# A change to a kernel

A Trainium2 kernel in raw Bass. Each change is traced through the code before it is run; then its result is given, and at the end why.

## The inputs

From the reference program:

~~~python
D_MODEL = 1024
BATCH = 1
SEQ = 512
DEPTH = 1
HEAD_DIM = D_MODEL // 16
RET_HEADS = 8
NSA_HEADS = 8
NSA_KV_GROUPS = 2
HEADS_PER_GROUP = NSA_HEADS // NSA_KV_GROUPS
RET_WIDTH = RET_HEADS * HEAD_DIM
NSA_WIDTH = NSA_HEADS * HEAD_DIM
MIX_WIDTH = RET_WIDTH + NSA_WIDTH
KV_WIDTH = NSA_KV_GROUPS * HEAD_DIM
RET_CHUNK = 128
RET_ROPE_BASE = 10000.0
NSA_ROPE_BASE = 500000.0
ROPE_DIM = HEAD_DIM // 4
CMP_BLOCK = 32
CMP_STRIDE = 16
CMP_HIDDEN = 256
SLC_BLOCK = 64
SLC_TOPK = 16
WINDOW = 512
NSA_QBLK = 64
NEG = -1e30
BIG = 1e9
EPS = 1e-6
SPLITS = (RET_WIDTH, RET_WIDTH, RET_WIDTH, RET_WIDTH, NSA_WIDTH, 6 * KV_WIDTH, 3 * NSA_HEADS, NSA_WIDTH)
PROJ_WIDTH = sum(SPLITS)
CHUNK = 64
HEAD_DIM_2 = 64
H_SB = 8
H_CH = 8
W_SB = H_SB * HEAD_DIM_2
W_CH = H_CH * HEAD_DIM_2
MIX_WIDTH_2 = W_SB + W_CH
LOOKBACK = 8
BAND = (LOOKBACK + 1) * CHUNK
REL_CLIP = 128
Q_BLOCK = 128
D_FF = 2816
PLE_DIM = 256
NEG_INF = -1e30
_drawn_inputs = setup_inputs
def setup_inputs(seed=0):
    out = dict(first_inputs(seed))
    for name, value in second_inputs(seed + 1).items():
        if name != "x":
            out[name + "_2"] = value
    return out
def setup_inputs(seed=0):
    import zlib
    import numpy as np
    out = dict(_drawn_inputs(seed))
    spreads = {}
    factors = {'g_post': 2.729,
     'cmp_pe_k': 8.0,
     'cmp_w1_k': 2.773,
     'cmp_w2_k': 2.838,
     'cmp_pe_v': 4.865,
     'rel_bias_2': 8.0,
     'g_ffn2_pre_2': 2.855,
     'g_ffn2_post_2': 4.161}
    for name, (base, spread) in spreads.items():
        noise = np.random.default_rng([zlib.crc32(name.encode()), seed]).standard_normal(out[name].shape)
        drawn = base * np.exp(spread * noise) if base else spread * noise
        out[name] = __import__('jax').numpy.asarray(drawn.astype(out[name].dtype))
    for name, factor in factors.items():
        out[name] = (out[name] * factor).astype(out[name].dtype)
    return out
~~~

## The kernel

This version passes the check below. Parts that the changes do not touch are left out, as marked.

~~~python
from contextlib import ExitStack
import numpy as np
import concourse.bass as bass
from concourse import mybir
P = 128
SEQ = 512
DM = 1024
KT = DM // P
TT = SEQ // P
HD = 64
NH = 8
FF = 2816
# ... lines 13 to 23 left out
EXP_LN_SET, SQRT_SET, SILU_SET = 6, 3, 18
# ... lines 25 to 32 left out
N_DENSE = 218
# ... lines 34 to 36 left out
OUT_BANK = (2, 3, 0, 1, 7, 5, 2, 3, 0, 1, 2, 3, 0, 1, 2, 3)
HALF = SEQ // 2
ADA = 24
ADA_GATES = ((16, 4), (20, 4))
FIRST = 6
# ... lines 42 to 48 stand in the diff
def build(nc, a):
    with ExitStack() as ctx:
        base = nc.sbuf_base
        base = (base + 63) // 64 * 64
        KB = 1024
        OFF_X = base
        OFF_U = OFF_X + 16 * KB
# ... lines 56 to 58 left out
        OFF_T = OFF_H + 96 * KB
# ... lines 60 to 64 left out
        UH = at("UH", OFF_U, [P, KT, SEQ], F32R)
# ... lines 66 to 68 left out
        RAW = at("RAW", OFF_RAW, [P, SLOTS, 1024])
        WH = at("WH", OFF_WH, [P, SLOTS, 1024], F32R)
        WL = at("WL", OFF_RAW, [P, SLOTS, 1024], F32R)
# ... lines 72 to 75 left out
        WADA = hb("WADA", 0, [P, ADA, DM])
# ... lines 77 to 94 left out
        KPH, KPL = hb("KPH", 48, [P, 4, P], F32R), hb("KPL", 50, [P, 4, P], F32R)
# ... lines 96 to 113 left out
        KEPT_AT = {"p1": (64, 72, 80, 88), "p2": (16, 24, 64, 72, 80, 32, 40, 88), "p6": ("w0", "w1", 64, 72, 0, 32, 40, 8),
                   "pg": (88, 64, 16, 24, 48, 56, 72, 80)}
        KEPT = {kb: (hb(f"KEPT_H{kb}", kb, [P, 1024], F32R), hb(f"KEPT_L{kb}", kb + 4, [P, 1024], F32R))
                for kb in (0, 8, 16, 24, 32, 40, 48, 56, 64, 72, 80, 88)}
        for n in range(2):
            KEPT[f"w{n}"] = tuple(at(f"KEPT_W{n}{part}", OFF_WH + (2 * n + part) * 4 * KB, [P, 1024], F32R) for part in range(2))
# ... lines 120 to 124 left out
        T = [at(f"T{n}", OFF_T + n * 2 * KB, [P, SEQ]) for n in range(12)]
# ... lines 126 to 129 left out
        POSI = at("POSI", OFF_T + 11 * 2 * KB, [P, SEQ], I32)
        SQ = at("SQ", OFF_U + 16 * KB, [P, 4, SEQ])
        CROW = at("CROW", OFF_T + 4 * 2 * KB, [P, DM])
# ... lines 133 to 141 left out
        CONST = small("CONST", [P, 5, P])
        IDENT, SWAP, ONES, CENTER, HEAD_ONES = (CONST[:, n, :] for n in range(5))
# ... lines 144 to 147 left out
        COLS = small("COLS", [P, 4])
# ... lines 149 to 152 left out
        DOTS = small("DOTS", [P, ADA])
# ... lines 154 to 158 left out
        NMAX = small("NMAX", [P, 8])
        SUMS = small("SUMS", [P, 8])
        RECS = small("RECS", [P, 8])
        assert top[0] <= nc.sbuf_usable_end, (top[0], nc.sbuf_usable_end)
        V_BADA, V_GPRE, V_GPOST = 0, 24, 32
# ... lines 164 to 170 stand in the diff
        pair_here = [sem(f"pair_here{k}") for k in range(KT)]
        c_here, vecs_here = sem("c_here"), sem("vecs_here")
        const_here, tabs_here, x_here, x_rest, pos_here = sem("const_here"), sem("tabs_here"), sem("x_here"), sem("x_rest"), sem("pos_here")
        x_again, w1_here, w1_rest, decay_here, w2_here = sem("x_again"), sem("w1_here"), sem("w1_rest"), sem("decay_here"), sem("w2_here")
        bias_here, bias_rest, x_saved, ple_here, out_done = sem("bias_here"), sem("bias_rest"), sem("x_saved"), sem("ple_here"), sem("out_done")
        w_hi, w_lo, mm = sem("w_hi"), sem("w_lo"), sem("mm")
        class Chain:
            def __init__(self, eng, name):
                self.eng, self.sem, self.n = eng, sem(name), 0
            def done(self, ins):
                self.n += 1
                ins.then_inc(self.sem, 1)
                self.eng.wait_ge(self.sem, self.n)
# ... lines 184 to 186 left out
            def mark(self, ins):
                self.n += 1
                ins.then_inc(self.sem, 1)
                return ins
        def wait(eng, s, value):
            if value > 0:
                eng.wait_ge(*((s.sem, s.base + value) if isinstance(s, Event) else (s, value)))
        uses, last = {}, {}
        def use(phase, index, bank, event, value):
            uses[phase, index] = (bank, last.get(bank))
            last[bank] = (event, value)
        def plan_banks():
            n, gates = 0, 0
            for d in range(32):
                bank = n if d < 8 else n % 4
                if P1_KIND[d] == ROT:
                    use("p1", d, bank, E["q_mul"], P1_ROT[d] + 1)
                elif P1_KIND[d] == GATE:
                    gates += 1
                    use("p1", d, bank, E["gates"], gates)
                elif P1_KIND[d] == CMP:
                    use("p1", d, bank, E["k_flat"], 8 * (d - 20 + 1))
                n += P1_KIND[d] != TOK
            for first, up, down, t, n0 in (("p2", "f1", "d1", 0, 0), ("p6", "f2", "d2", 4, FT)):
# ... lines 211 to 218 left out
                for m in range(8):
                    use(down, m, DOWN_BANK[m], E["y_copy"], 8 * (t + 3) + SECOND_HALF.index(m) + 1)
# ... lines 221 to 228 left out
        E = {n: Event(n) for n in (
            "silu_c converted ada_dot gain_cols x_sq angle sines x_stats x_scaled u_t u_hi u_lo "
            "y_copy y_sq y_sum y_st y_ln y_rstd y_t x_new nu_hi nu_lo n_sq n_sum n_st n_ln n_rstd half "
            "q_mul q_swap q_rot q_hi q_lo v_hi v_lo k_flat gates "
            "ret_s ret_p ret_hi ret_lo ret_pv gn_x gn_c gn_sq gn_g gn_v gn_ln gn_std gn_m gn_hi gn_lo "
            "cmp_h cmp_silu cmp_dup cmp_kv cmp_kh cmp_kl cmp_bd cmp_st cmp_sc cmp_s cmp_sub cmp_exp cmp_p cmp_t cmp_tc "
# ... lines 235 to 248 left out
        R_BANK = [B[3], B[4], B[5], B[6]]
# ... lines 250 to 307 left out
        def pair_rows(h):
            return slice(64 * (h % 2), 64 * (h % 2) + 64)
        def nsa_unit(h, kind, i):
            g, j, L = h // 4, h % 4, (i + 1) * P
            rows, cols = slice(64 * g, 64 * g + 64), slice(i * P, (i + 1) * P)
            o = slice(kind * P + g * HD, kind * P + (g + 1) * HD)
            return {"h": h, "i": i, "L": L, "q": (QNH[rows, j, cols], QNL[rows, j, cols]),
# ... lines 315 to 317 left out
        def band_unit(h, i):
            L = (i + 1) * P
            rows, cols = slice(64 * (h % 2), 64 * (h % 2) + 64), slice(i * P, (i + 1) * P)
            o = slice(h * HD, (h + 1) * HD)
            return {"h": h, "i": i, "L": L, "q": (QBH[rows, h // 2, cols], QBL[rows, h // 2, cols]),
# ... lines 323 to 330 left out
        def _(sp):
            def load(d, slot):
                for d0 in (D_D1, D_D2):
                    if d0 <= d < d0 + 24:
                        part, m = divmod(d - d0, 8)
                        w = TAIL if part == 2 else 1024
                        sp.dma_start(RAW[:, slot, 0:w], a["stream"][d0 + 3 * m + part, :, 0:w]).then_inc(raw_here[slot], 16)
                        return
                source = {8: d + 4, 12: d - 4}.get(d // 4 * 4, d)
                sp.dma_start(RAW[:, slot, :], a["stream"][source]).then_inc(raw_here[slot], 16)
            def load_pair(k):
                sp.dma_start(WADA[:, k:k + KT + 1:KT, :],
                             a["w_ada"][0:2 * DM].rearrange("(s m p) k -> m p s k", s=2, p=P)[k]).then_inc(pair_here[k], 16)
            def load_gates(n):
# ... lines 345 to 370 stand in the diff
                    sp.wait_ge(mm, d - SLOTS + 1)
                load(d, d % SLOTS)
            for t in (8, 9):
                for k in range(KT):
                    wait(sp, E["x_new"], 8 * t + k + 1)
                    sp.dma_start(a["out"][k * P:(k + 1) * P, cols_of(t)], X[:, k, cols_of(t)]).then_inc(out_done, 16)
            sp.wait_ge(out_done, 16 * 2 * KT)
        @block.gpsimd
        def _(pool):
            def fetch(dst, src, s):
                pool.dma_start(dst, src).then_inc(s, 16)
# ... lines 382 to 390 stand in the diff
            wait(pool, E["u_t"], KT)
            fetch(DECAY[:, :, :], a["decay"], decay_here)
            def scale_weights(units, tag, between=lambda n: None):
                for n, x in enumerate(units):
# ... lines 395 to 402 left out
            pool.wait_ge(mm, D_P2)
# ... lines 404 to 477 left out
            pool.wait_ge(mm, D_P5 + 21)
            for h in range(2, 4):
                fetch(BIAS[h][:, :], a["bias"][:, h, :], bias_rest)
            def band_between(n):
                if n == 2:
                    pool.wait_ge(mm, D_P6)
# ... lines 484 to 499 left out
            pool.wait_ge(mm, D_D2)
# ... lines 501 to 506 left out
        def _(act):
            chain = Chain(act, "act_chain")
            def f(out, in_, func, **kw):
                return nc.scalar.activation(out, in_, func, **kw)
            def table_set(which):
                nc.scalar.add_instruction(mybir.InstLoadActFuncSet(
                    name=nc.get_next_instruction_name(), engine=mybir.EngineType.Activation, ins=[], outs=[],
                    act_func_set_id=which))
            def hi_of_weights(d):
                act.wait_ge(raw_here[d % SLOTS], 16 * (d // SLOTS + 1))
                if d in PHASE_OF:
                    phase, m = PHASE_OF[d]
                    hi = kept_weights(phase, m)[0]
                    if phase in ("d1", "d2"):
                        act.wait_ge(mm, d - m - (8 if m < 5 else 0))
                    f(hi[:, :], RAW[:, d % SLOTS, 0:hi.shape[1]], ACT.Copy).then_inc(w_hi, 1)
                else:
                    f(WH[:, d % SLOTS, :], RAW[:, d % SLOTS, :], ACT.Copy).then_inc(w_hi, 1)
# ... lines 525 to 528 left out
            def y_out(t, n, bank, Y, m=None):
                m = n if m is None else m
                y_square(t, n, bank[:, cols_of(t)])
                E["y_copy"].mark(f(Y[:, m, cols_of(t)], bank[:, cols_of(t)], ACT.Copy))
# ... lines 533 to 542 left out
            def next_hi(t, k, scale):
                h = cols_of(t)
                wait(act, E["x_new"], 8 * t + k + 1)
                if scale is None:
                    E["nu_hi"].mark(f(UH[:, k, h], X[:, k, h], ACT.Copy))
                    return
                E["nu_hi"].mark(f(UH[:, k, h], X[:, k, h], ACT.Copy, scale=scale[:, k:k + 1]))
                c = t
                if k >= 2:
# ... lines 552 to 562 stand in the diff
            for dst, src, here in ((VECS[:, :], a["vecs"], vecs_here),
                                   (ONES, a["const"][:, 2, :], vecs_here),
                                   (COLS[:, :], a["cols"], pos_here),
# ... lines 566 to 581 stand in the diff
            def u_high(k):
                wait(act, E["u_t"], k + 1)
                E["u_hi"].mark(f(UH[:, k, :], X[:, k, :], ACT.Copy))
# ... lines 585 to 591 stand in the diff
                                     (T[0][:, 0:4 * P], a["tri_mask"])):
                        act.dma_start(dst, src).then_inc(const_here, 16)
            wait(act, E["angle"], 1)
            wait(act, E["converted"], 2)
            act.wait_ge(tabs_here, 16 * 3)
            E["sines"].mark(f(T[1][:, :], T[8][:, :], ACT.Sin))
# ... lines 598 to 604 stand in the diff
                    wait(act, E["q_rot"], r + 1)
                    dst, scale = ROT_HI[r]
                    E["q_hi"].mark(f(dst, T[10][:, :], ACT.Copy, scale=scale))
                if d == 14:
                    wait(act, E["angle"], 2)
# ... lines 610 to 612 left out
                act.wait_ge(mm, d + 1)
                kind = P1_KIND[d]
                bank = B[uses["p1", d][0]] if kind != TOK else None
                if kind == ROT:
                    wait(act, E["q_rot"], P1_ROT[d] - 3)
                    for q in range(4):
                        here, other = slice(32 * q, 32 * q + 32), slice(32 * (q ^ 1), 32 * (q ^ 1) + 32)
                        ins = f(Q_RING[P1_ROT[d] % 4][here, :], bank[other, :], ACT.Copy)
                    E["q_swap"].mark(ins)
                elif kind == GATE:
                    E["gates"].mark(f(RG[:, d // 16, d % 4, :], bank[:, :], ACT.Silu))
                elif kind == TOK and d % 4 == 3:
                    for t in range(TT):
                        if d < 16:
                            E["v_hi"].mark(f(VRH[:, t, :], B[4 + t][:, :], ACT.Copy))
                        else:
                            f(GLS[:, t, :], B[4 + t][:, 256:280], ACT.Sigmoid)
                            E["v_hi"].mark(f(VNH[:, t, :], B[4 + t][:, 0:256], ACT.Copy))
            def gn_x(p):
                wait(act, E["gn_c"], p)
                for s in range(2):
                    wait(act, E["ret_pv"], 8 * p + 7 + s)
                    E["gn_x"].mark(f(T[10][pair_rows(s), :], B[s][0:HD, :], ACT.Copy))
# ... lines 636 to 644 left out
            def gn_hi(p):
                wait(act, E["gn_m"], p + 1)
                E["gn_hi"].mark(f(MRH[:, p, :], GM[:, p, :], ACT.Copy))
            for m in range(18):
                if 1 <= m < 17:
                    L = SEQ - P * ((m - 1) % 4)
                    for s in range(2):
# ... lines 652 to 654 left out
                        E["ret_hi"].mark(f(AH[:, u % 4, 0:L], R_RING[u % 4][:, 0:L], ACT.Copy))
                if m == 13:
                    wait(act, E["cmp_h"], 1)
                    E["cmp_silu"].mark(f(HIDT[:, :, :, :], B[7][:, 0:256].rearrange("p (a b n) -> p a b n", a=2, b=2)[:, :, :, 0:62], ACT.Silu))
# ... lines 659 to 667 left out
            def softmax_pairs(units, tag, ahead):
                N = len(units) // 2
                for m in range(N + 6):
# ... lines 671 to 678 left out
                    if m < N:
                        for s in range(2):
                            u = 2 * m + s
                            L, S = units[u]["L"], S_RING[u % 8]
# ... lines 683 to 730 left out
            def project_out(phase, d0, t, scale, up):
# ... lines 732 to 740 left out
                for m in range(8):
                    act.wait_ge(mm, d0 + m + 1)
# ... lines 743 to 751 left out
            def mlp_up(d0, n0, t, scale):
# ... lines 753 to 758 left out
                for j in range(4):
                    if j >= 2:
                        hi_of_weights(d0 + j + 2)
                    if j % 2 == 0:
                        act.wait_ge(f_g, n0 + j // 2 + 1)
                        f(T[2 + j // 2][:, :], T[j // 2][:, :], ACT.Silu).then_inc(f_s, 1)
                    else:
                        act.wait_ge(f_h, n0 + j // 2 + 1)
                        f(HH[:, j // 2, :], T[5][:, :], ACT.Copy).then_inc(f_hh, 1)
                c4 = d0 // 4
                with act.Fori(1, 11) as i:
                    for j in range(4):
                        nxt = (j + 2) % 4
                        act.wait_ge(raw_here[nxt], i * 16 + 16 * (c4 + 1 + (j >= 2)))
                        f(WH[:, nxt, :], RAW[:, nxt, :], ACT.Copy).then_inc(w_hi, 1)
                        if j % 2 == 0:
                            act.wait_ge(f_g, i * 2 + (n0 + j // 2 + 1))
                            f(T[2 + j // 2][:, :], T[j // 2][:, :], ACT.Silu).then_inc(f_s, 1)
                        else:
                            act.wait_ge(f_h, i * 2 + (n0 + j // 2 + 1))
                            f(HH[:, i * 2 + j // 2, :], T[5][:, :], ACT.Copy).then_inc(f_hh, 1)
            def mlp_down(d0, t, scale):
# ... lines 781 to 793 left out
                for n, m in enumerate(SECOND_HALF):
                    act.wait_ge(mm, d0 + 16 + n + 1)
# ... lines 796 to 818 left out
            def sb_weights(u):
                L = sb_len(u)
# ... lines 821 to 823 left out
            def sb_weights_hi(u):
                L = sb_len(u)
# ... lines 826 to 836 left out
            def head_out(tag, h, Y, done, count):
                p = h // 2
                wait(act, done, count)
# ... lines 840 to 853 left out
            def stick_breaking(n):
                for v, (due, t, bank, (VH, VL), closes) in enumerate(V_TILES):
                    if due == n:
                        if closes:
                            act.wait_ge(mm, D_P5 + 12 if v < 4 else D_P6)
# ... lines 859 to 903 left out
            for m in range(KT + 2):
                if m < KT:
                    if m % 4 == 3:
                        act.wait_ge(mm, D_PP + m // 4 + 1)
                    else:
                        wait(act, E["pp"], m - m // 4 + 1)
                    E["ep"].mark(f(EP[:, m, :], B[uses["pp", m][0]][:, :], ACT.Copy))
# ... lines 911 to 916 left out
            for n in range(17):
# ... lines 918 to 921 left out
                if n < 16:
# ... lines 923 to 925 left out
                    else:
                        act.wait_ge(mm, D_PG + m + 1)
# ... lines 928 to 931 left out
                if n == 9:
                    table_set(EXP_LN_SET)
                    y_rms(8)
            table_set(EXP_LN_SET)
            y_rms(9)
        @block.vector
        def _(dve):
            chain = Chain(dve, "dve_chain")
            v = nc.vector
            tt, ts, stt = v.tensor_tensor, v.tensor_scalar, v.scalar_tensor_tensor
            def lo_of_weights(d):
                dve.wait_ge(w_hi, d + 1)
                if d in PHASE_OF:
                    hi, lo = kept_weights(*PHASE_OF[d])
                    tt(lo[:, :], RAW[:, d % SLOTS, 0:hi.shape[1]], hi[:, :], ALU.subtract).then_inc(w_lo, 1)
                else:
                    tt(WL[:, d % SLOTS, :], RAW[:, d % SLOTS, :], WH[:, d % SLOTS, :], ALU.subtract).then_inc(w_lo, 1)
            def next_u(t, n, Y, gain, scale, last_stage=False):
# ... lines 950 to 953 left out
                if 1 <= n <= KT:
                    k = n - 1
                    wait(dve, E["y_t"], 8 * t + k + 1)
                    E["x_new"].mark(stt(X[:, k, h], T_RING[k % 4][:, h], gain[:, k:k + 1], X[:, k, h], ALU.mult, ALU.add))
                if n >= 2 and not last_stage:
                    k = n - 2
                    wait(dve, E["nu_hi"], 8 * t + k + 1)
                    if scale is None:
                        E["nu_lo"].mark(tt(UL[:, k, h], X[:, k, h], UH[:, k, h], ALU.subtract))
# ... lines 963 to 987 stand in the diff
                                        ALU.add, ALU.mult))
            def gate_modulation(first, end):
                for n, (m, many) in enumerate(ADA_GATES):
                    if m == first:
                        dve.wait_ge(pair_here[n], 32)
                for m in range(first, end):
                    dots(m)
                wait(dve, E["ada_dot"], end)
                chain.done(tt(MOD[:, first:end], DOTS[:, first:end], VECS[:, V_BADA + first:V_BADA + end], ALU.add))
# ... lines 997 to 1018 stand in the diff
            v.tensor_copy(TRI[:, :, :], T[0][:, 0:2 * P].rearrange("p (a n) -> p a n", a=2))
            E["converted"].mark(v.tensor_copy(MASKB[:, :, :], T[0][:, 2 * P:4 * P].rearrange("p (a n) -> p a n", a=2)))
            def finish_tables(n):
                wait(dve, E["sines"], 2 * n + 2)
                ts(T[2 * n + 1][:, :], T[2 * n + 1][:, :], COLS[:, 2:3], None, ALU.mult)
                chain.done(tt(T[2 * n][:, :], T[2 * n][:, :], T[2 * n][:, :], ALU.mult))
                chain.done(ts(T[2 * n][:, :], T[2 * n][:, :], -2.0, 1.0, ALU.mult, ALU.add))
            finish_tables(0)
            for d in range(32):
                r = ROT_DONE.get(d)
                if r is not None:
                    C, S = (T[0], T[1]) if r < 8 else (T[2], T[3])
                    wait(dve, E["q_swap"], r + 1)
                    wait(dve, E["q_lo"], r)
                    tt(T[11][:, :], Q_RING[r % 4][:, :], S[:, :], ALU.mult)
# ... lines 1034 to 1040 stand in the diff
                    wait(dve, E["q_hi"], r + 1)
                    E["q_lo"].mark(stt(ROT_LO[r], T[10][:, :], ROT_HI[r][1], ROT_HI[r][0], ALU.mult, ALU.subtract))
                if d == 13:
                    reduced(T[3][:, :], T[2][:, :])
                if 12 <= d < 16:
# ... lines 1046 to 1050 left out
                if kind == CMP:
                    dve.wait_ge(mm, d + 1)
                    kv = d - 20
                    bank = B[uses["p1", d][0]]
                    for g in range(2):
                        rows = slice(64 * g, 64 * g + 64)
# ... lines 1057 to 1071 left out
            def compressed_keys_values():
                wait(dve, E["cmp_kv"], 1)
                for g in range(2):
                    rows = slice(64 * g, 64 * g + 64)
                    tt(KCF[rows, 1, 0:NC], B[7][rows, g * NC:(g + 1) * NC], T[2][rows, NC:SEQ:16], ALU.mult)
                    chain.done(tt(KCF[rows, 2, 0:NC], B[7][rows, 64 + g * NC:64 + (g + 1) * NC], T[3][rows, NC:SEQ:16], ALU.mult))
                    chain.done(tt(KCF[rows, 0, 0:NC], KCF[rows, 1, 0:NC], KCF[rows, 2, 0:NC], ALU.add))
                for j in range(4):
                    cols = slice(32 * j, 32 * j + 32)
                    E["cmp_kh"].mark(v.tensor_copy(KPH[:, j, cols], KCF[:, 0, :]))
                wait(dve, E["cmp_kh"], 4)
                for j in range(4):
                    cols = slice(32 * j, 32 * j + 32)
                    E["cmp_kl"].mark(tt(KPL[:, j, cols], KCF[:, 0, :], KPH[:, j, cols], ALU.subtract))
                for g in range(2):
                    for j in range(4):
                        rows = slice(32 * j, 32 * j + 32)
# ... lines 1089 to 1099 left out
            for m in range(18):
                if m in (8, 12, 16):
                    gn_g((m - 8) // 4)
                if m < 16:
                    L = SEQ - P * (m % 4)
# ... lines 1105 to 1109 left out
                if 1 <= m < 17:
                    L = SEQ - P * ((m - 1) % 4)
# ... lines 1112 to 1225 left out
            def mlp_up(d0, n0):
                for j in range(4):
# ... lines 1228 to 1230 left out
                    dve.wait_ge(mm, d0 + j + 1)
# ... lines 1232 to 1241 left out
                with dve.Fori(1, 11) as i:
                    for j in range(4):
                        nxt = (j + 2) % 4
                        dve.wait_ge(w_hi, i * 4 + (d0 + j + 3))
                        tt(WL[:, nxt, :], RAW[:, nxt, :], WH[:, nxt, :], ALU.subtract).then_inc(w_lo, 1)
                        at_n = n0 + j // 2 + 1
                        dve.wait_ge(mm, i * 4 + (d0 + j + 1))
# ... lines 1249 to 1284 left out
            def sb_clamp(u):
                L = sb_len(u)
# ... lines 1287 to 1289 left out
            def sb_soft(u):
                L = sb_len(u)
# ... lines 1292 to 1297 left out
            def sb_weights_lo(u):
                L = sb_len(u)
                wait(dve, E["sb_hi"], u + 1)
                E["sb_lo"].mark(tt(ALS[:, u % 4, 0:L], P_RING[u % 4][:, 0:L], AHS[:, u % 4, 0:L], ALU.subtract))
            for c in range(8):
# ... lines 1303 to 1310 left out
                dve.wait_ge(mm, D_P5 + c + 1)
# ... lines 1312 to 1317 left out
            def stick_breaking(n):
# ... lines 1319 to 1322 left out
                if n in P5_EVICT:
                    i = P5_EVICT[n]
                    dve.wait_ge(mm, D_P5 + 4 + i + 1)
# ... lines 1326 to 1376 left out
            for n in range(KT + 2):
                next_u(7, n, Y_U, SC, None)
                if n in (6, 9):
                    lo_of_weights(D_PG + n // 3)
            PLE_GAIN = VEC2[:, V2_PLE:V2_PLE + 8]
            for n in range(16):
# ... lines 1383 to 1385 left out
                if n < 4:
                    lo_of_weights(D_PG + 4 + n)
# ... lines 1388 to 1397 left out
        def _(pe):
            mat = nc.tensor.matmul
            def stats(k, bank):
                wait(pe, E["x_sq"], k + 1)
                E["x_stats"].mark(mat(bank[:, :], ONES, SQ[:, k % 4, :], start=(k == 0), stop=(k == KT - 1)))
            def y_stats(t):
# ... lines 1404 to 1407 left out
                E["y_st"].mark(mat(B[4][:, h], ONES, T[7][:, h], start=True, stop=False))
                wait(pe, E["y_sq"], 8 * t + KT)
                E["y_st"].mark(mat(B[4][:, h], ONES, T[9][:, h], start=False, stop=True))
            def n_stats(t):
                h, c = cols_of(t), t
                wait(pe, E["n_sum"], 6 * c + 6)
                E["n_st"].mark(mat(B[5][:, h], ONES, T[4][:, h], start=True, stop=False))
                wait(pe, E["n_sq"], 8 * c + KT)
                E["n_st"].mark(mat(B[5][:, h], ONES, T[3][:, h], start=False, stop=True))
            def keep_clock(n, operand, bank):
                for _ in range(n):
                    mat(bank[:, :], operand[:, 0:P], operand, start=True, stop=True)
            def wtile(W, d, n, width=P):
                return W[:, d % SLOTS, n * width:(n + 1) * width]
# ... lines 1422 to 1426 left out
            def feature_chunk(d, out, uh, ul):
                pe.wait_ge(w_lo, d + 1)
                for k in range(KT):
                    ins = mm3(out[:, :], wtile(WH, d, k), wtile(WL, d, k), uh(k), ul(k), k == 0, k == KT - 1)
# ... lines 1431 to 1437 stand in the diff
                    hi, lo = kept_weights("p1", d) if d < 4 else (WH[:, d % SLOTS, :], WL[:, d % SLOTS, :])
                    ks = slice(k * P, (k + 1) * P)
                    ins = mm3((bank_of("p1", d) if k == 0 else B[d])[:, :], hi[:, ks], lo[:, ks], UH[:, k, :], UL[:, k, :],
                              k == 0, k == KT - 1)
                    if k == KT - 1:
                        ins.then_inc(mm, 1)
            def half_chunk(d, out, uh, ul, t, done, ready=None, between=None, tiles=range(KT)):
                h = cols_of(t)
                hi, lo = kept_weights(*PHASE_OF[d]) if d in PHASE_OF else (WH[:, d % SLOTS, :], WL[:, d % SLOTS, :])
                pe.wait_ge(w_lo, d + 1)
                for k in tiles:
# ... lines 1449 to 1452 left out
                    ks = slice(k * P, (k + 1) * P)
                    ins = mm3(out[:, h], hi[:, ks], lo[:, ks], uh(k)[:, h], ul(k)[:, h], k == 0, k == KT - 1)
                if done is mm:
                    ins.then_inc(mm, 1)
                elif done is not None:
                    done.mark(ins)
            def u_ready(t):
                return lambda k: wait(pe, E["nu_lo"], 8 * t + k + 1)
            def token_chunk(d, q, N):
                pe.wait_ge(w_lo, d + 1)
                for kk in range(2):
                    k = 2 * q + kk
                    for t in range(TT):
                        cols = slice(t * P, (t + 1) * P)
                        ins = mm3(B[4 + t][:, 0:N], UH[:, k, cols], UL[:, k, cols], wtile(WH, d, kk, N), wtile(WL, d, kk, N),
                                  k == 0, k == KT - 1)
# ... lines 1469 to 1476 stand in the diff
                kind = P1_KIND[d]
                if kind == TOK:
                    if d % 4 == 0:
                        wait(pe, E["q_mul"], 8)
                        wait(pe, E["v_lo"], 4 if d > 16 else 0)
                    token_chunk(d, d % 4, 512 if d < 16 else 280)
                elif d < FIRST:
                    if d == 0:
                        first_chunks()
                else:
                    out = bank_of("p1", d)
# ... lines 1488 to 1493 left out
            def compress_hidden(part):
                kv, hf = part // 8, part // 4 % 2
                for lp in range(4 * (part % 4), 4 * (part % 4) + 4):
                    ins = mat(B[7][:, (2 * kv + hf) * 64:(2 * kv + hf) * 64 + 62], W1[:, kv, lp, hf * P:(hf + 1) * P],
                              FC[kv][:, lp, :, :], start=(lp == 0), stop=(lp == 15))
                return ins
            def compress_second():
                pe.wait_ge(w2_here, 32)
                wait(pe, E["cmp_silu"], 1)
                for swapped in range(2):
                    for hf in range(2):
                        mat(B[7][:, 64 * swapped:64 * swapped + 62], W2K[:, hf, swapped, :], HIDT[:, 0, hf, :],
                            start=(hf == 0), stop=(hf == 1))
                wait(pe, E["cmp_dup"], 2)
                for g in range(2):
                    for hf in range(2):
                        ins = mat(B[7][:, P + HD * g:P + HD * (g + 1)], HV4[:, hf, g, :, :], W2V[:, hf, :],
                                  start=(hf == 0), stop=(hf == 1))
                E["cmp_kv"].mark(ins)
            def score_pair(outs, fixed, moving, stop, start=True):
                for x, y in ((0, 0), (0, 1), (1, 0)):
                    ins = [mat(outs[s], fixed[s][x], moving[s][y], start=start and x + y == 0, stop=stop and x == 1) for s in range(2)]
                return ins
            def gn_c(p):
                wait(pe, E["gn_x"], 2 * p + 2)
                wait(pe, E["gn_ln"], p) if p < 3 else wait(pe, E["ret_p"], 32)
                E["gn_c"].mark(mat(GN_BANK[p][:, :], CENTER, T[10][:, :], start=True, stop=True))
            def gn_v(p):
                wait(pe, E["gn_sq"], p + 1)
                E["gn_v"].mark(mat(GN_BANK[p][:, :], HEAD_ONES, T[11][:, :], start=True, stop=True))
            for m in range(18):
                if m < 16:
                    p, kj = divmod(m, 4)
                    cols, L = slice(kj * P, (kj + 1) * P), SEQ - P * kj
                    wait(pe, E["ret_p"], 2 * m - 2)
                    done = score_pair([R_BANK[(2 * m + s) % 4][:, 0:L] for s in range(2)],
# ... lines 1530 to 1533 left out
                if 2 <= m < 18:
                    p, kj = divmod(m - 2, 4)
                    L = SEQ - P * kj
# ... lines 1537 to 1559 left out
            def softmax_pairs(units, tag, ahead, first):
                N = len(units) // 2
                for m in range(N + 4):
                    ahead(m)
                    if m < N:
                        pair = units[2 * m:2 * m + 2]
                        L = pair[0]["L"]
# ... lines 1567 to 1573 left out
                    if 3 <= m < N + 3:
                        for s in range(2):
# ... lines 1576 to 1584 left out
                            for b in range(units[u]["i"] + 1):
                                cols = slice(b * P, (b + 1) * P)
# ... lines 1587 to 1601 left out
            def nsa_ahead(m):
                if m == 1:
                    gn_c(3)
                if m == 2:
                    wait(pe, E["cmp_kl"], 4)
                    for j in range(4):
                        done = score_pair([B[g][:, :] for g in range(2)], [(KPH[pair_rows(g), j, :], KPL[pair_rows(g), j, :]) for g in range(2)],
# ... lines 1609 to 1612 left out
                if m == 3:
                    for g in range(2):
                        wait(pe, E["cmp_sc"], g + 1)
                        for i in range(TT):
                            cols = slice(i * P, (i + 1) * P)
# ... lines 1618 to 1651 left out
            def mlp_up(phase, d0, n0, t):
# ... lines 1653 to 1663 left out
                with pe.Fori(1, 11) as i:
                    for j in range(4):
                        pe.wait_ge(w_lo, i * 4 + (d0 + j + 1))
# ... lines 1667 to 1669 left out
                        ins.then_inc(mm, 1)
            def mlp_down(phase, d0, t, hidden):
                wait(pe, E["y_rstd"], t)
                wait(pe, E["n_rstd"], t)
                for part in range(2):
                    for m in range(8):
                        d = d0 + 8 * part + m
                        pe.wait_ge(w_lo, d + 1)
# ... lines 1678 to 1683 left out
                        ins.then_inc(mm, 1)
                pe.wait_ge(f_hl, hidden + FT)
                for n in range(16):
                    m, h = SECOND_HALF[n - 8] if n >= 8 else n, cols_of(n // 8)
                    hi, lo = kept_weights(phase, m)
                    pe.wait_ge(w_lo, d0 + 16 + m + 1)
# ... lines 1690 to 1698 left out
                    E["half"].mark(ins) if n < 8 else ins.then_inc(mm, 1)
# ... lines 1700 to 1715 left out
            def sb_scores(u):
                h, kj = sb_unit(u)
                p, cols, L = h // 2, slice(kj * P, (kj + 1) * P), SEQ - P * kj
                done = score_pair([sb_bank(u + s)[:, 0:L] for s in range(2)],
# ... lines 1720 to 1723 left out
            def sb_later_sums(u):
                h, kj = sb_unit(u)
                L = SEQ - P * kj
# ... lines 1727 to 1762 left out
            def features_step(i, k):
                d = D_P5 + 12 + i
                bank = B[uses["p5", 8 + i][0]]
                if k == 0:
                    bank_of("p5", 8 + i)
                    pe.wait_ge(w_lo, d + 1)
                ins = mm3(bank[:, :], wtile(WH, d, k), wtile(WL, d, k), UH[:, k, :], UL[:, k, :], k == 0, k == KT - 1)
                if k == KT - 1:
                    ins.then_inc(mm, 1)
            def values_step(pair, s, k):
                (tiles, banks, d0, parts), t = P5_PAIRS[pair], P5_PAIRS[pair][0][s]
                d, cols = d0 + k // 2, slice(t * P, (t + 1) * P)
                if pair % 2 == 0:
                    pe.wait_ge(w_lo, d + 1)
# ... lines 1777 to 1780 left out
                if pair % 2 == 1 and s == 1 and k % 2 == 1:
                    ins.then_inc(mm, 1)
# ... lines 1783 to 1817 left out
            for c in range(2):
                d = D_PP + c
                pe.wait_ge(w_lo, d + 1)
                for m in range(4 * c, 4 * c + 4):
# ... lines 1822 to 1825 left out
                    ins.then_inc(mm, 1) if m % 4 == 3 else E["pp"].mark(ins)
# ... lines 1827 to 1834 left out
def constants():
# ... lines 1836 to 1852 left out
    cols = np.stack([ret, nsa, sign, np.zeros(P)], 1).astype(np.float32)
# ... lines 1854 to 1927 left out
~~~

## The check

Each version is built for the chip and then run in the instruction-level simulator with its race detector on. The run must end, and the outputs must be finite and agree with the reference within bounds. A version can fail by a data race, a semaphore race, a deadlock, NaN or inf, wrong values, a read of memory that it has not written, or a refusal by the build. The simulator fills memory that was never written with NaN and refuses most reads of bytes that still belong to an earlier tile.

## Change 1, to the kernel above

~~~diff
--- before.py
+++ after.py
@@ -42,7 +42,6 @@
 FIRST_STEPS = ([(0, 0), (0, 1), (1, 0), (1, 1), (0, 2), (1, 2)] + [(2, d) for d in range(3)] + [(k, 3) for k in range(3)]
                + [(3, d) for d in range(4)] + [(k, 4) for k in range(4)] + [(4, d) for d in range(5)] + [(k, 5) for k in range(5)]
                + [(k, d) for k in range(5, 8) for d in range(6)])
-POOL_SHIFTS = (5, 6)
 SLOTS = 4
 ROT, TOK, GATE, CMP = "rot", "tok", "gate", "cmp"
 P1_KIND = [ROT] * 8 + [GATE] * 4 + [TOK] * 4 + [ROT] * 4 + [CMP] * 2 + [ROT] * 2 + [TOK] * 4 + [GATE] * 4
@@ -164,7 +163,9 @@
         V_F1PRE, V_F1POST, V_MPRE, V_MPOST = 40, 48, 56, 64
         VEC2 = small("VEC2", [P, 32])
         V2_F2PRE, V2_F2POST, V2_PLE, V2_SB, V2_BAND = 0, 8, 16, 24, 28
-        B = [nc.alloc_psum_tensor(f"B{n}", [P, SEQ], F32) for n in range(8)]
+        B = [nc.alloc_psum_tensor(f"B{n}", [P, SEQ], F32) for n in range(6)]
+        CROW_P = nc.alloc_psum_tensor("CROW_P", [P, 2 * SEQ], F32)
+        B += [CROW_P[:, n * SEQ:(n + 1) * SEQ] for n in range(2)]
         def sem(name):
             return ctx.enter_context(nc.semaphore(name))
         raw_here = [sem(f"raw_here{n}") for n in range(SLOTS)]
@@ -345,26 +346,19 @@
                 m, many = ADA_GATES[n]
                 sp.dma_start(WADA[:, m:m + many, :],
                              a["w_ada"][m * P:(m + many) * P].rearrange("(m p) k -> p m k", p=P)).then_inc(pair_here[n], 16)
-            sp.dma_start(CROW[:, :], a["c"].partition_broadcast(P)).then_inc(c_here, 16)
+            sp.dma_start(CROW[0:1, :], a["c"]).then_inc(c_here, 16)
+            load_pair(0)
             for k in range(2):
                 sp.dma_start(X[:, 4 * k:4 * k + 4, :],
                              a["x"][4 * k * P:(4 * k + 4) * P].rearrange("(k p) n -> p k n", p=P)).then_inc((x_here, x_rest)[k], 16)
             for n in range(4):
-                load_pair(n)
+                load_pair(n + 1)
                 load(n, n)
-            load_pair(4)
-            sp.wait_ge(w_lo, 1)
-            load(4, 0)
-            load_pair(5)
-            sp.wait_ge(w_lo, 2)
-            load(5, 1)
-            load_pair(6)
-            load_pair(7)
-            for d in range(6, N_DENSE):
-                if d == 8:
-                    sp.wait_ge(mm, 4)
-                    for n in range(2):
-                        load_gates(n)
+            for k in range(5, KT):
+                load_pair(k)
+            for d in range(SLOTS, N_DENSE):
+                if d in (10, 11):
+                    load_gates(d - 10)
                 if d - SLOTS in PHASE_OF:
                     sp.wait_ge(w_lo, d - SLOTS + 1)
                 else:
@@ -382,9 +376,6 @@
             wait(pool, E["x_rstd"], 2)
             for k in range(KT):
                 E["x_scaled"].mark(nc.gpsimd.tensor_tensor(X[:, k, :], X[:, k, :], T[6][:, :], ALU.mult))
-            for m in POOL_SHIFTS:
-                pool.wait_ge(pair_here[m], 16)
-                E["x_scaled"].mark(nc.gpsimd.tensor_tensor(WADA[:, m, :], WADA[:, m, :], CROW[:, :], ALU.mult))
             fetch(VEC2[:, :], a["vec2"], tabs_here)
             fetch(PE2[:, :, :], a["pe2"], tabs_here)
             fetch(CMASK[:, :, :, :], a["cmask"], tabs_here)
@@ -552,11 +543,10 @@
                     wait(act, E["n_sum"], 6 * c + max(1, k - 2))
                 E["n_sq"].mark(f(T[2 + k % 2][:, h], X[:, k, h], ACT.Square))
             def squares(src, k):
-                wait(act, E["x_stats"], k - 3)
+                wait(act, E["x_stats"], k - 1 if k >= 4 else 0)
                 return E["x_sq"].mark(f(SQ[:, k % 4, :], src, ACT.Square))
             def rms(bank, tile):
-                wait(act, E["x_stats"], KT)
-                table_set(EXP_LN_SET)
+                wait(act, E["x_stats"], KT + 2)
                 E["x_rstd"].mark(f(tile[:, :], bank[:, :], ACT.Ln, scale=1.0 / DM, bias=EPS))
                 wait(act, E["x_rstd"], 1)
                 E["x_rstd"].mark(f(tile[:, :], tile[:, :], ACT.Exp, scale=-0.5))
@@ -566,16 +556,14 @@
                                    (POSI[:, :], a["positions"].partition_broadcast(P), pos_here)):
                 act.dma_start(dst, src).then_inc(here, 16)
             act.wait_ge(c_here, 16)
-            E["silu_c"].mark(f(CROW[:, :], CROW[:, :], ACT.Silu))
+            E["silu_c"].mark(f(CROW[0:1, :], CROW[0:1, :], ACT.Silu))
+            table_set(EXP_LN_SET)
             for k in range(KT):
                 act.wait_ge(x_here if k < 4 else x_rest, 16)
                 squares(X[:, k, :], k)
             rms(B[5], T[6])
             hi_of_weights(0)
             def u_full(k):
-                if k in POOL_SHIFTS:
-                    wait(act, E["x_scaled"], KT + POOL_SHIFTS.index(k) + 1)
-                    E["ada_dot"].mark(f(WADA[:, k, :], WADA[:, k, :], ACT.Copy, accum_out=DOTS[:, k:k + 1]))
                 wait(act, E["x_scaled"], k + 1)
                 wait(act, E["gain_cols"], k + 1)
                 E["u_t"].mark(f(X[:, k, :], X[:, k, :], ACT.Identity, scale=GS[:, k:k + 1], bias=MOD[:, k:k + 1]))
@@ -585,7 +573,9 @@
             for k in range(KT):
                 u_full(k)
                 u_high(k)
-                if k < 5:
+                if k == 1:
+                    f(CROW[:, :], CROW_P[:, :], ACT.Copy)
+                if k < 7:
                     hi_of_weights(k + 1)
                 if k == 3:
                     for dst, src in ((CONST[:, 0:2, :], a["const"][:, 0:2, :]), (CONST[:, 3:5, :], a["const"][:, 3:5, :]),
@@ -598,7 +588,7 @@
             E["sines"].mark(f(T[0][:, :], T[8][:, :], ACT.Sin, scale=0.5))
             wait(act, E["sines"], 2)
             for d in range(32):
-                if FIRST <= d + 2 < 32:
+                if FIRST + 2 <= d + 2 < 32:
                     hi_of_weights(d + 2)
                 if d in ROT_DONE:
                     r = ROT_DONE[d]
@@ -963,25 +953,19 @@
                     else:
                         E["nu_lo"].mark(stt(UL[:, k, h], X[:, k, h], scale[:, k:k + 1], UH[:, k, h], ALU.mult, ALU.subtract))
             E["converted"].mark(v.memset(UH[:, KT - 1, :].bitcast(F32), 0.0))
-            dve.wait_ge(pos_here, 16 * 2)
-            chain.done(v.tensor_copy(T[10][:, :], POSI[:, :]))
             def reduced(r, q):
                 chain.done(ts(q, r, 1.0 / TWO_PI, ROUND, ALU.mult, ALU.add))
                 chain.done(ts(q, q, ROUND, None, ALU.subtract))
                 for part in TWO_PI_PARTS:
                     chain.done(stt(r, q, -part, r, ALU.mult, ALU.add))
                 E["angle"].mark(ts(r, r, PI, -PI, ALU.min, ALU.max))
-            chain.done(ts(T[8][:, :], T[10][:, :], COLS[:, 0:1], None, ALU.mult))
-            chain.done(ts(T[3][:, :], T[10][:, :], COLS[:, 1:2], None, ALU.mult))
-            reduced(T[8][:, :], T[7][:, :])
             def dots(m):
-                E["ada_dot"].mark(stt(WADA[:, m, :], WADA[:, m, :], 1.0, CROW[:, :], ALU.mult, ALU.mult,
+                E["ada_dot"].mark(stt(WADA[:, m, :], WADA[:, m, :], 1.0, (CROW_P if m < 2 * KT else CROW)[:, :], ALU.mult, ALU.mult,
                                       accum_out=DOTS[:, m:m + 1]))
             def modulation(k):
                 dve.wait_ge(pair_here[k], 16)
                 dots(KT + k)
-                if k not in POOL_SHIFTS:
-                    dots(k)
+                dots(k)
                 wait(dve, E["ada_dot"], 2 * k + 2)
                 chain.done(tt(MOD[:, k:k + KT + 1:KT], DOTS[:, k:k + KT + 1:KT], VECS[:, V_BADA + k:V_BADA + k + KT + 1:KT], ALU.add))
                 E["gain_cols"].mark(stt(GS[:, k:k + 1], MOD[:, KT + k:KT + k + 1], 1.0, VECS[:, V_GPRE + k:V_GPRE + k + 1],
@@ -997,22 +981,26 @@
             def u_low(k):
                 wait(dve, E["u_hi"], k + 1)
                 E["u_lo"].mark(tt(UL[:, k, :], X[:, k, :], UH[:, k, :], ALU.subtract))
-            wait(dve, E["silu_c"], 1)
             dve.wait_ge(vecs_here, 32)
+            wait(dve, E["x_stats"], 2)
             modulation(0)
+            dve.wait_ge(pos_here, 16 * 2)
+            chain.done(v.tensor_copy(T[10][:, :], POSI[:, :]))
+            chain.done(ts(T[8][:, :], T[10][:, :], COLS[:, 0:1], None, ALU.mult))
+            chain.done(ts(T[3][:, :], T[10][:, :], COLS[:, 1:2], None, ALU.mult))
+            reduced(T[8][:, :], T[7][:, :])
+            modulation(1)
             lo_of_weights(0)
-            modulation(1)
+            modulation(2)
             u_low(0)
             lo_of_weights(1)
             u_low(1)
-            for k in range(2, 6):
+            for k in range(3, KT):
                 modulation(k)
-                lo_of_weights(k)
-                u_low(k)
-            modulation(6)
-            modulation(7)
-            u_low(6)
+                u_low(k - 1)
+                lo_of_weights(k - 1)
             u_low(7)
+            lo_of_weights(7)
             dve.wait_ge(tabs_here, 16 * 3)
             dve.wait_ge(const_here, 16 * 3)
             v.tensor_copy(IDB[:, :], IDENT)
@@ -1034,7 +1022,7 @@
                     E["q_mul"].mark(tt(T[10][:, :], B[uses["p1", ROT_AT[r]][0]][:, :], C[:, :], ALU.mult))
                     wait(dve, E["q_mul"], r + 1)
                     E["q_rot"].mark(tt(T[10][:, :], T[10][:, :], T[11][:, :], ALU.add))
-                if FIRST <= d + 2 < 32:
+                if FIRST + 2 <= d + 2 < 32:
                     lo_of_weights(d + 2)
                 kind = P1_KIND[d]
                 if r is not None:
@@ -1431,7 +1419,7 @@
                 ins.then_inc(mm, 1)
             def first_chunks():
                 pe.wait_ge(w_lo, 1)
-                keep_clock(12, KEPT[KEPT_AT["p1"][0]][0][:, 0:SEQ], B[7])
+                keep_clock(12, KEPT[KEPT_AT["p1"][0]][0][:, 0:SEQ], B[4])
                 for k, d in FIRST_STEPS:
                     wait(pe, E["u_lo"], k + 1)
                     pe.wait_ge(w_lo, d + 1)
@@ -1469,8 +1457,12 @@
                 ins.then_inc(mm, 1)
             u_in = (lambda k: UH[:, k, :]), (lambda k: UL[:, k, :])
             wait(pe, E["converted"], 1)
-            keep_clock(24, UH[:, KT - 1, :], B[7])
+            keep_clock(24, UH[:, KT - 1, :], B[4])
             pe.wait_ge(vecs_here, 32)
+            wait(pe, E["silu_c"], 1)
+            for n in range(2):
+                cols = slice(n * SEQ, (n + 1) * SEQ)
+                E["x_stats"].mark(mat(CROW_P[:, cols], ONES[0:1, :], CROW[0:1, cols], start=True, stop=True))
             for k in range(KT):
                 stats(k, B[5])
             for d in range(32):
~~~

### Trace

1. The hunks, in order.
 - `POOL_SHIFTS` is removed.
 - B[6] and B[7] become slices of the new `CROW_P` ([P, 1024] F32, two banks).
 - SP loads `c` into `CROW[0:1, :]` only, issues the pairs and weights in a new order, and moves the gate loads to d=10 and 11.
 - Pool drops its two WADA products.
 - `squares` and `rms` wait on shifted `x_stats` counts, and the table set loads earlier.
 - ACT runs Silu on one row, drops its accumulations into DOTS, copies CROW_P to CROW at k=1, and converts weights 1 to 7 early.
 - The p1 loops on ACT and DVE convert from d+2=8.
 - DVE reads CROW_P in `dots`, and its start is reordered.
 - PE's keep_clock moves to B[4], and two broadcast matmuls precede the stats.

2. PSUM space and slices. Six 2 KiB tensors plus one of 4 KiB make 16 KiB, the full partition. The slices are 0:512 and 512:1024, one bank each, so each matmul output stays in one bank. Later uses such as `B[7][:, 0:256].rearrange(...)` slice an access pattern again, which is ordinary slicing.

3. The broadcast. Who writes CROW row 0? SP does (`c_here`), then ACT waits 16, applies Silu and marks `silu_c`. PE waits `vecs_here` 32 for ONES and `silu_c` 1, then runs `mat(CROW_P[:, cols], ONES[0:1, :], CROW[0:1, cols], start=True, stop=True)`. K is 1, both operands are fp32 at partition 0, and N is 512. ONES serves the sum with `scale=1.0 / DM`, so its entries are 1 and each partition receives silu(c). Rows 1 to 127 of CROW are not read here. The shape of `a["c"]` is not printed, so whether its rank matches `CROW[0:1, :]` cannot be settled.

4. `x_stats` counts. The broadcasts give 1 and 2; stats(k) gives k+3. `squares(k)` reuses slot k%4, which needs stats(k-4), value k-1. For k=4 the wait is 3, for k=7 it is 6; k<4 needs none. `rms` waits 10, the last stat. DVE waits 2 before `modulation(0)`, exactly the two broadcasts.

5. `dots`. One tensor input is in PSUM and one in SBUF, so the limit of one PSUM input in the Trainium skill, "PSUM — Partial Sum Buffer", is kept. The `ada_dot` count is 2 per k on DVE alone: the waits are 2 at k=0, 8 at k=3 and 16 at k=7. Gates then continue at 17, matching `wait(dve, E["ada_dot"], end)`. Removing the ACT marks therefore leaves the counts whole.

6. CROW for the gates. ACT's full copy is unmarked. Does DVE see it before `dots(16)`? `u_low(2)` waits for `u_hi` 3, marked by a later ACT instruction on the same strict FIFO, so the copy precedes it. The copy overwrites row 0, which PE read before `x_stats` 2; ACT has already waited for 10. CROW occupies T[4] and T[5]; the angle work uses T[3], T[7], T[8], T[10] and T[11], and rstd uses T[6]. No overlap follows.

7. Simultaneous reads of CROW_P. At k=1 ACT reads both banks while DVE may be in `modulation(2)` or `modulation(3)`, reading the same banks. Does anything order them? `u_low(1)` waits only for `u_hi` 2, which precedes the copy, so nothing does. The Trainium skill, on PSUM, says two engines on one bank and quadrant collide on silicon even when both only read. Both accesses read finished data, so no value depends on the order. Whether the race detector counts a pair of reads as a conflict is not shown by any printed line; this remains the open risk.

8. Reuse of banks 6 and 7. PE first writes B[6] at d=6, after `first_chunks` waited for `u_lo` 8. DVE marks that in `u_low(7)`, after `modulation(7)`, and that wait on `u_hi` 8 follows ACT's copy. All CROW_P reads are over. Bank 4 receives only keep_clock output before chunk 4 starts it afresh on the same engine, and bank 5's Ln finished before any u existed.

9. Weight slots. For d=4 to 7 SP waits `w_lo` d-3, since chunks 0 to 3 are kept elsewhere. DVE marks lo(0) after `modulation(1)`, lo(1) after `u_low(0)`, lo(2) in trip k=3, and lo(6) in trip k=7, then lo(7). ACT's hi(4) comes at k=3 and needs load 4, hence `w_lo` 1; hi(7) at k=6 needs `w_lo` 4, from DVE's trip k=4, which needs nothing later from ACT than `u_hi` 4. Is there a cycle? Each ACT trip depends on DVE work needing earlier ACT trips, so none. Load 8 overwrites slot 0, where WL of chunk 4 lies, and waits mm 5, when chunk 4 is done.

10. Loop join. ACT and DVE now resume at d=6 with chunk 8; chunks 0 to 7 were converted before, so none is skipped or repeated. hi(8) needs load 8, mm 5, which PE reaches from `w_lo` up to 6. PE's d=6 and 7 need `w_lo` 7 and 8, both already marked without the loop. The loop can start.

11. Gate loads. WADA entry m sits at 4m KB, so m=16 to 23 covers 64 to 96 KB, the p1 kept weights. The removed `sp.wait_ge(mm, 4)` protected them. At d=10, SP has passed d=9's wait, mm 6, and at d=11, mm 7; chunks 0 to 3 are complete. `pair_here[0]` and `[1]` go to 32 after DVE's waits for 16, since mm 6 needs every `u_lo`. The placement of the gate_modulation calls is left out.

12. Moved position code. DVE still waits `pos_here` 32 before POSI and COLS, and ACT still waits `angle` 1 before Sin. The EXP_LN set is loaded after Silu and before Ln, with only Square between. Pool's removed block fed only the two ACT accumulations that are also gone.

13. Weighing: counts, slot reuse, bank reuse and progress all close. The riskiest new access is ACT's copy of CROW_P beside DVE's dots; its data dependences close through `x_stats` 10 and `u_hi` 3, while the pair of reads is unordered. If the checker treats read against read as a bank conflict, that is what would fail first. The likelier forecast is a pass.

Verdict before the run: it passes the check (chance of passing: 64 in 100).

### Result

The version failed with a data race.

~~~text
PsumBankConflict: PSUM bank conflict (core 0): Activation READ(CROW_P) and the earlier DVE READ(CROW_P) both use PSUM bank 6, partitions 0-31, and nothing orders them: the earlier instruction is DVE instruction #21 and engine Activation is only synchronized with DVE instructions through #18.
Prior Instruction I-3897 : DVE TensorScalarPtr out=[dt.float32@WADA_60_set+2048:[[24576, 128], [1, 1024]], dt.float32@DOTS_209_set+2:[[24, 128], [1, 1]]] in=[dt.float32@WADA_60_set+2048:[[24576, 128], [1, 1024]], 1, dt.float32@CROW_P_set:[[1024, 128], [1, 1024]]] op0=AluOpType.mult reverse0=False op1=AluOpType.mult reverse1=False apply_transpose=False is_tensor_scalar_addr=False is_scalar_tensor_tensor=True is_tensor_tensor_scan=False negate_second_output=False  update:S[ada_dot]++1
Current Instruction I-1483 : ACT Activation out=[dt.float32@CROW_195_set:[[1024, 128], [1, 1024]]] in=[dt.float32@CROW_P_set:[[1024, 128], [1, 1024]], 0, 1, 0] func=ActivationFunctionType.Copy 
~~~

## Trying a fix

Step 7 of the trace names the fault. The message's earlier access is DVE #21: offset 2048 in `WADA` and 2 in `DOTS` make it `dots(2)`. Activation's copy at k=1 is synchronized only through #18, and both use bank 6.

~~~diff
--- before.py
+++ after.py
@@ -574,6 +574,4 @@
                 u_full(k)
                 u_high(k)
-                if k == 1:
-                    f(CROW[:, :], CROW_P[:, :], ACT.Copy)
                 if k < 7:
                     hi_of_weights(k + 1)
@@ -1000,4 +998,5 @@
                 u_low(k - 1)
                 lo_of_weights(k - 1)
+            chain.done(v.tensor_copy(CROW[:, :], CROW_P[:, :]))
             u_low(7)
             lo_of_weights(7)
~~~

All reads of `CROW_P` are now on DVE, and `chain.done` completes the copy before `u_lo` 8 lets PE reuse banks 6 and 7, and before the gates read `CROW`. DVE's wait for `x_stats` 2 orders the overwrite of row 0 behind Silu and both broadcasts. No event count changes, and the chain counts itself. What remains is a second fault, hidden so far, in the new load order or in left-out lines that use banks 6 and 7. Chance of passing: 85 in 100.

The patched version passed the check.

The run confirms that no unordered pair of accesses to `CROW_P` is left; the patched version was not run on a chip. The patch cures the fault: its last reader and all `dots` reads are on DVE. Given up is the overlap of ACT's copy with DVE's work, as DVE now copies 1024 columns before `u_low(7)`. The broadcast and the new load order stay.

## Why change 1 failed

The deciding rule comes from the message and from the Trainium skill, "PSUM — Partial Sum Buffer": two engines on one bank and quadrant collide even when both only read. Before the change no such pair existed here, because SP broadcast `c` into all partitions of CROW in SBUF, and `dots` read it there.

A chip is at risk too: the skill measured ScalarE-read against VectorE-read as an error, with mostly wrong data, when the accesses overlap.

The trace in hindsight. Step 7 found the exact pair, said "so nothing does", and cited the skill's rule on reads. It then called it unknown "whether the race detector counts a pair of reads as a conflict", and step 13 forecast a pass on data dependences. The assumption was that harmless values make the order irrelevant. The skill says that colliding reads mostly return wrong data, so the step's "no value depends on the order" is false for silicon. The result answers the question that the step left open.

The printed lines sufficed for the fault: ACT's copy follows its wait for `gain_cols` 2, and nothing holds DVE's next `dots` behind the copy.

Step 8 is right that the CROW_P reads end before PE's d=6 write; in the patched version DVE's own order and `u_lo` 8 give this. The recounted numbers in steps 4, 9 and 11 hold. The trace named no second fault, and the passing run showed none.

To carry over. When a change moves a shared operand into PSUM, list every engine that reads or writes its banks and find an order, through one wait or a chain of them, between any two engines' accesses to the same bank and quadrant, reads against reads included; agreement of the data does not order a bank.
